# Narrower score matmuls in the chunk-level recurrence, and a shorter ScalarE/VectorE sequence for the convolution branch's layernorm and SiLU

A Trainium2 kernel in raw Bass, reviewed for correctness before it was run.

## The reference

~~~python
import jax, jax.numpy as jnp
from jax import lax
import numpy as np
D_MODEL = 1024
BATCH = 1
SEQ = 512
DEPTH = 1
HGRN_HEADS = 8
HGRN_DK = 128
HGRN_DV = 128
HGRN_WIDTH = HGRN_HEADS * HGRN_DK
HGRN_CHUNK = 64
CONV_CH = D_MODEL // 2
CONV_WIDTH = 31
N_EXPERTS = 16
N_GROUPS = 4
EXPERTS_PER_GROUP = N_EXPERTS // N_GROUPS
TOP_K = 2
EXPERT_FF = 512
IN_COLS = 4 * HGRN_WIDTH + 2 * CONV_CH + 2 * D_MODEL
EPS = 1e-6
kernel_name = "hgrn2_conformer_gated_moe_adaln"
def _rmsnorm(x, g):
    xf = x.astype(jnp.float32)
    y = xf * lax.rsqrt(jnp.mean(xf * xf, axis=-1, keepdims=True) + EPS)
    return (y * g.astype(jnp.float32)).astype(x.dtype)
def _layernorm(x, g, b):
    xf = x.astype(jnp.float32)
    mu = jnp.mean(xf, axis=-1, keepdims=True)
    var = jnp.mean(jnp.square(xf - mu), axis=-1, keepdims=True)
    y = (xf - mu) * lax.rsqrt(var + EPS)
    return (y * g.astype(jnp.float32) + b.astype(jnp.float32)).astype(x.dtype)
def _modulate(h, shift, scale):
    return h * (1.0 + scale[:, None, :]) + shift[:, None, :]
def _hgrn2_chunkwise(q, k, v, log_f):
    B, S, H, DK = q.shape
    DV = v.shape[-1]
    N, C = S // HGRN_CHUNK, HGRN_CHUNK
    def to_chunks(t):
        return t.astype(jnp.float32).reshape(B, N, C, H, t.shape[-1]).transpose(1, 0, 3, 2, 4)
    qc, kc, vc = to_chunks(q), to_chunks(k), to_chunks(v)
    bc = jnp.cumsum(to_chunks(log_f), axis=-2)
    causal = jnp.tril(jnp.ones((C, C), dtype=bool))[:, :, None]
    def step(state, inp):
        q_, k_, v_, b_ = inp
        diff = b_[:, :, :, None, :] - b_[:, :, None, :, :]
        decay = jnp.where(causal, jnp.exp(jnp.where(causal, diff, 0.0)), 0.0)
        scores = jnp.einsum('bhtk,bhsk,bhtsk->bhts', q_, k_, decay)
        o_intra = jnp.einsum('bhts,bhsv->bhtv', scores, v_)
        o_inter = jnp.einsum('bhtk,bhkv->bhtv', q_ * jnp.exp(b_), state)
        b_last = b_[:, :, -1, :]
        k_dec = k_ * jnp.exp(b_last[:, :, None, :] - b_)
        new_state = jnp.exp(b_last)[..., None] * state + jnp.einsum('bhsk,bhsv->bhkv', k_dec, v_)
        return new_state, o_intra + o_inter
    state0 = jnp.zeros((B, H, DK, DV), jnp.float32)
    _, out = lax.scan(step, state0, (qc, kc, vc, bc))
    return out.transpose(1, 0, 3, 2, 4).reshape(B, S, H, DV).astype(v.dtype)
def _token_mixer(h, w_in, lb, onorm_g, w_o_hgrn, conv_w, conv_b, ln_g, ln_b, w_o_conv, w_out):
    B, S, _ = h.shape
    proj = h @ w_in
    cuts = [HGRN_WIDTH, 2 * HGRN_WIDTH, 3 * HGRN_WIDTH, 4 * HGRN_WIDTH,
            4 * HGRN_WIDTH + CONV_CH, 4 * HGRN_WIDTH + 2 * CONV_CH,
            4 * HGRN_WIDTH + 2 * CONV_CH + D_MODEL]
    q, fz, i, og, ca, cb, gate_a, gate_b = jnp.split(proj, cuts, axis=-1)
    f = lb + (1.0 - lb) * jax.nn.sigmoid(fz.astype(jnp.float32))
    log_f = jnp.log(f)
    k = (1.0 - f).astype(h.dtype)
    hs = (B, S, HGRN_HEADS, HGRN_DK)
    o = _hgrn2_chunkwise((q * (HGRN_DK ** -0.5)).reshape(hs), k.reshape(hs),
                         jax.nn.silu(i).reshape(B, S, HGRN_HEADS, HGRN_DV), log_f.reshape(hs))
    o = _rmsnorm(o, onorm_g).reshape(B, S, HGRN_HEADS * HGRN_DV) * jax.nn.silu(og)
    y_a = o @ w_o_hgrn
    u = ca * jax.nn.sigmoid(cb)
    kern = conv_w.astype(u.dtype).reshape(CONV_WIDTH, 1, CONV_CH)
    u = lax.conv_general_dilated(u, kern, window_strides=(1,), padding=[(CONV_WIDTH - 1, 0)],
                                 dimension_numbers=('NWC', 'WIO', 'NWC'),
                                 feature_group_count=CONV_CH) + conv_b
    u = jax.nn.silu(_layernorm(u, ln_g, ln_b))
    y_b = u @ w_o_conv
    merged = jax.nn.sigmoid(gate_a) * y_a + jax.nn.sigmoid(gate_b) * y_b
    return merged @ w_out
def _moe(h, w_router, router_bias, w_gate, w_up, w_down):
    B, S, D = h.shape
    T = B * S
    hf = h.reshape(T, D)
    scores = jax.nn.sigmoid((hf @ w_router).astype(jnp.float32))
    sel = scores + router_bias.astype(jnp.float32)
    grp = sel.reshape(T, N_GROUPS, EXPERTS_PER_GROUP)
    group_score = lax.top_k(grp, 2)[0].sum(-1)
    g_idx = jnp.argmax(group_score, axis=-1)
    in_grp = jnp.take_along_axis(grp, g_idx[:, None, None], axis=1)[:, 0]
    _, loc = lax.top_k(in_grp, TOP_K)
    e_idx = g_idx[:, None] * EXPERTS_PER_GROUP + loc
    w = jnp.take_along_axis(scores, e_idx, axis=1)
    w = w / jnp.sum(w, axis=-1, keepdims=True)
    comb = jnp.einsum('tk,tke->te', w, jax.nn.one_hot(e_idx, N_EXPERTS, dtype=jnp.float32)).astype(h.dtype)
    y = jnp.zeros_like(hf)
    for e in range(N_EXPERTS):
        a = jax.nn.silu(hf @ w_gate[e]) * (hf @ w_up[e])
        y = y + comb[:, e:e + 1] * (a @ w_down[e])
    return y.reshape(B, S, D)
def setup_inputs(seed: int = 0) -> dict:
    key = jax.random.key(seed)
    ks = jax.random.split(key, 24)
    f32 = jnp.float32
    def nrm(k, shape, scale):
        return jax.random.normal(k, shape, f32) * scale
    H_DV = HGRN_HEADS * HGRN_DV
    return {
        "x": nrm(ks[0], (BATCH, SEQ, D_MODEL), 1.0),
        "c": nrm(ks[1], (BATCH, D_MODEL), 1.0),
        "w_ada": nrm(ks[2], (DEPTH, D_MODEL, 6 * D_MODEL), 0.5 * D_MODEL ** -0.5),
        "b_ada": nrm(ks[3], (DEPTH, 6 * D_MODEL), 0.02),
        "norm_mix_g": 1.0 + nrm(ks[4], (DEPTH, D_MODEL), 0.02),
        "w_in": nrm(ks[5], (DEPTH, D_MODEL, IN_COLS), D_MODEL ** -0.5),
        "hgrn_lb_logits": nrm(ks[6], (DEPTH, HGRN_WIDTH), 0.5),
        "hgrn_onorm_g": 1.0 + nrm(ks[7], (DEPTH, HGRN_HEADS, HGRN_DV), 0.02),
        "w_o_hgrn": nrm(ks[8], (DEPTH, H_DV, D_MODEL), H_DV ** -0.5),
        "conv_w": nrm(ks[9], (DEPTH, CONV_WIDTH, CONV_CH), CONV_WIDTH ** -0.5),
        "conv_b": nrm(ks[10], (DEPTH, CONV_CH), 0.02),
        "conv_ln_g": 1.0 + nrm(ks[11], (DEPTH, CONV_CH), 0.02),
        "conv_ln_b": nrm(ks[12], (DEPTH, CONV_CH), 0.02),
        "w_o_conv": nrm(ks[13], (DEPTH, CONV_CH, D_MODEL), CONV_CH ** -0.5),
        "w_out": nrm(ks[14], (DEPTH, D_MODEL, D_MODEL), D_MODEL ** -0.5),
        "norm_ffn_g": 1.0 + nrm(ks[15], (DEPTH, D_MODEL), 0.02),
        "w_router": nrm(ks[16], (D_MODEL, N_EXPERTS), D_MODEL ** -0.5),
        "router_bias": nrm(ks[17], (N_EXPERTS,), 0.01),
        "w_gate_e": nrm(ks[18], (DEPTH, N_EXPERTS, D_MODEL, EXPERT_FF), D_MODEL ** -0.5),
        "w_up_e": nrm(ks[19], (DEPTH, N_EXPERTS, D_MODEL, EXPERT_FF), D_MODEL ** -0.5),
        "w_down_e": nrm(ks[20], (DEPTH, N_EXPERTS, EXPERT_FF, D_MODEL), EXPERT_FF ** -0.5),
        "final_norm_g": 1.0 + nrm(ks[21], (D_MODEL,), 0.02),
    }
def reference(x, c, w_ada, b_ada, norm_mix_g, w_in, hgrn_lb_logits, hgrn_onorm_g, w_o_hgrn,
              conv_w, conv_b, conv_ln_g, conv_ln_b, w_o_conv, w_out, norm_ffn_g,
              w_router, router_bias, w_gate_e, w_up_e, w_down_e, final_norm_g):
    p = jax.nn.softmax(hgrn_lb_logits.astype(jnp.float32), axis=0)
    lower_bounds = jnp.cumsum(p, axis=0) - p[0:1]
    c_act = jax.nn.silu(c)
    for l in range(DEPTH):
        mod = c_act @ w_ada[l] + b_ada[l]
        sh1, sc1, g1, sh2, sc2, g2 = jnp.split(mod, 6, axis=-1)
        h = _modulate(_rmsnorm(x, norm_mix_g[l]), sh1, sc1)
        x = x + g1[:, None, :] * _token_mixer(h, w_in[l], lower_bounds[l], hgrn_onorm_g[l], w_o_hgrn[l],
                                              conv_w[l], conv_b[l], conv_ln_g[l], conv_ln_b[l],
                                              w_o_conv[l], w_out[l])
        h = _modulate(_rmsnorm(x, norm_ffn_g[l]), sh2, sc2)
        x = x + g2[:, None, :] * _moe(h, w_router, router_bias, w_gate_e[l], w_up_e[l], w_down_e[l])
    return _rmsnorm(x, final_norm_g)
_drawn_inputs = setup_inputs
def setup_inputs(seed=0):
    import zlib
    import numpy as np
    out = dict(_drawn_inputs(seed))
    spreads = {}
    factors = {'norm_mix_g': 4.899,
     'hgrn_onorm_g': 22.958,
     'conv_b': 34.136,
     'conv_ln_g': 51.424,
     'conv_ln_b': 64.0,
     'final_norm_g': 7.608,
     'norm_ffn_g': 8.0,
     'router_bias': 8.0}
    for name, (base, spread) in spreads.items():
        noise = np.random.default_rng([zlib.crc32(name.encode()), seed]).standard_normal(out[name].shape)
        drawn = base * np.exp(spread * noise) if base else spread * noise
        out[name] = __import__('jax').numpy.asarray(drawn.astype(out[name].dtype))
    for name, factor in factors.items():
        out[name] = (out[name] * factor).astype(out[name].dtype)
    return out
~~~

## The kernel before

This version passed the check below.

Parts that the change does not touch are left out, as marked.

~~~python
from contextlib import ExitStack
import concourse.bass as bass
from concourse import mybir
import numpy as np
F32 = mybir.dt.float32
F32R = mybir.dt.float32r
I32 = mybir.dt.int32
ACT = mybir.ActivationFunctionType
ALU = mybir.AluOpType
AX = mybir.AxisListType
P = 128
T = 512
D = 1024
KT = D // P
TT = T // P
QH = 4
DK = 128
QSCALE = DK ** -0.5
CC = 512
CT = CC // P
CW = 31
PADW = CW - 1
NE = 16
FF = 512
EPS = 1e-6
CHW = 256
NUNIT = QH * TT
NLEV = 7
NJ = 24
NPAIR = 2 * T
PADIDX = 1 << 14
C_C, C_BADA, C_GMIX, C_LB, C_ON = 0, 8, 24, 32, 40
C_CW, C_CB, C_LG, C_LB2, C_WR = 48, 48 + CT * CW, 52 + CT * CW, 56 + CT * CW, 60 + CT * CW
C_ALL = C_WR + KT * NE
K_ID, K_ONE, K_MD, K_MC, K_MV, K_TRI, K_IO = 0, 128, 256, 384, 512, 640, 768
K_W4, K_VAL = K_IO + P, K_IO + P + 4
K_ALL = K_VAL + 2 * TT
ADA_DVE = (4, 1, 2, 3, 7)
# ... lines 39 to 51 left out
def trunk_kernel(nc, xT, x, cols, consts, masks, w_ada, b_ada_row, w_in, w_o_hgrn, w_o_conv,
# ... lines 53 to 65 left out
    with ctx:
# ... lines 67 to 75 left out
        for r, n in (("HT", 32768), ("WRAW", 16384), ("WS", 32768), ("F", 8192), ("K", 8192),
                     ("Q", 8192), ("V", 8192), ("TOT", 8192), ("OG", 8192), ("DG", 8192),
                     ("ST", 8192), ("UACC", 4 * CT * (T + PADW) + 8192), ("CS", 16384),
                     ("ON0", 16384), ("COLS", 4 * C_ALL), ("CONST", 4 * K_ALL),
                     ("MASK", 4 * NLEV * 64), ("TMP", 4096), ("RST", 2048), ("SMALL", 1024)):
# ... lines 81 to 86 left out
        f_t = at("f_t", "F", [P, QH, T])
        k_t = at("k_t", "K", [P, QH, T])
        q_t = at("q_t", "Q", [P, QH, T])
        v_t = at("v_t", "V", [P, TT, QH * DK])
# ... lines 91 to 99 left out
        for l in range(1, NLEV + 1):
            tot.append(at(f"tot{l}", "TOT", [P, 2048 >> l], F32, off[l]))
        u_t = at("u_t", "UACC", [P, CT, T + PADW])
        usq = at("usq", "UACC", [P, CT, T])
        acc = at("acc", "UACC", [P, CT, T], F32, 4 * CT * (T + PADW))
        cs_hi = at("cs_hi", "CS", [P, CT, T], F32R)
        cs_lo = at("cs_lo", "CS", [P, CT, T], F32R, 8192)
        xt_t = at("xt_t", "ON0", [P, KT, T])
        xsq = at("xsq", "CS", [P, KT, T])
        ada_c = at("ada_c", "UACC", [P, 8, CHW], F32, 4 * CT * (T + PADW))
        ada_w = [at(f"ada_w{i}", r, [P, KT, CHW]) for i, r in
                 enumerate(("F", "K", "Q", "V", "TOT", "OG", "DG", "ST"))]
# ... lines 112 to 122 left out
        gffn = at("gffn", "TMP", [P, D])
        cols_t = at("cols_t", "COLS", [P, C_ALL])
        con_t = at("con_t", "CONST", [P, K_ALL])
        mask_t = at("mask_t", "MASK", [P, NLEV * 64], I32)
# ... lines 127 to 165 left out
        proj = ctx.enter_context(nc.psum_tensor("proj", [P, 2, 512], F32))
        pp = ctx.enter_context(nc.psum_tensor("pp", [P, 1024], F32))
        ha = ctx.enter_context(nc.psum_tensor("ha", [P, 4, 512], F32))
# ... lines 169 to 174 left out
        sem = lambda name: ctx.enter_context(nc.semaphore(name))
# ... lines 176 to 222 left out
        s_l1 = sem("ln_pe")
        s_ld = sem("ln_dve")
        s_la = sem("ln_act")
        s_ch = sem("cs_hi_done")
        s_cl = sem("cs_lo_done")
# ... lines 228 to 300 left out
        SLOT = {}
# ... lines 302 to 311 left out
        O_NORM, O_SPLIT = {}, {}
# ... lines 313 to 318 left out
        POOL_SPLITS = [steps[at_step[z]][2] + 1 for z in (("q", 4), ("q", 6), ("gb", 4), ("gb", 6))]
# ... lines 320 to 322 left out
        for (s0, s1), n in taps.items():
            for q in range(s0, s1):
                total_taps += n
                conv_upto[q] = total_taps
        assert total_taps == CW * CT
        merged_steps = [at_step[("ya", i)] for i in range(8)]
        ADA_AT = [51, 53, 55] + [q for q in range(at_step[("ga", 0)], at_step[("ya", 7)] + 1) if q % 4 != 3]
# ... lines 330 to 356 left out
        NCH = len(chunks)
        @block.sync
        def _(sp):
            sp.dma_start(cols_t[:, :], cols).then_inc(s_par, 16)
            sp.dma_start(con_t[:, :], consts).then_inc(s_par, 16)
            sp.dma_start(xt_t[:, :, :], xT.rearrange("(k p) t -> p k t", p=P)).then_inc(s_xt, 16)
# ... lines 363 to 430 left out
        def _(pe):
            def mm3(outap, a_hi, a_lo, b_hi, b_lo, first, last):
                pe.matmul(outap, a_hi, b_hi, start=first, stop=False)
                pe.matmul(outap, a_hi, b_lo, start=False, stop=False)
                return pe.matmul(outap, a_lo, b_hi, start=False, stop=last)
            pe.wait_ge(s_par, 16 * 2)
            for k in range(KT):
                pe.wait_ge(s_xsq, k + 1)
                mm = pe.matmul(pp[:, 0:T], mean_d, xsq[:, k, :], start=(k == 0), stop=(k == KT - 1))
            mm.then_inc(s_p0, 1)
            pe.wait_ge(s_ca, 1)
            for pc in (0, 4, 5, 1, 6, 2, 3, 7):
                if pc not in ADA_DVE:
                    pe.wait_ge(s_ada[pc], 16)
                else:
                    pe.wait_ge(s_ac[pc], KT)
                for j in (2 * pc, 2 * pc + 1):
                    cs = slice(P * (j % 2), P * (j % 2) + P)
                    dst = ha[:, pc % 4, 2 * (pc // 4) + j % 2:2 * (pc // 4) + j % 2 + 1]
                    if pc not in ADA_DVE:
                        for k in range(KT):
                            mm = pe.matmul(dst, ada_w[pc][:, k, cs], cact[:, k:k + 1],
                                           start=(k == 0), stop=(k == KT - 1))
                    else:
                        mm = pe.matmul(dst, ada_c[:, pc, cs], ones[:, 0:1], start=True, stop=True)
                if pc in (4, 1, 2, 7):
                    mm.then_inc(s_p0, 1)
            def level(qd, l):
                if l == 0:
                    for h in range(QH):
                        evacuated(pe, at_step[("q", 4 * qd + h)])
                    pe.wait_ge(s_dg, 4 * qd + 4)
                    if qd == 0:
                        pe.wait_ge(s_sq0, 1)
                    for u in range(NUNIT):
                        mm = pe.matmul(pp[:, u:u + 1], dg_t[:, u // TT, P * (u % TT):P * (u % TT) + P],
                                       ones[:, 0:1], start=True, stop=True)
                    mm.then_inc(s_lvl, 1)
                    return
                m = 1 << (l - 1)
                pe.wait_ge(s_st, 8 * qd + l)
                if l > 1:
                    pe.wait_ge(s_qu, NLEV * qd + l - 1)
                    pe.wait_ge(s_ku, NLEV * qd + l - 1)
                else:
                    pe.wait_ge(s_k, 4 * qd + 4)
                for u in range(NUNIT):
                    h, c = u // TT, u % TT
                    mm = pe.matmul(pp[:, 64 * u:64 * u + 64], k_t[:, h, P * c:P * c + P],
                                   tblk(q_t[:, h, P * c:P * c + P], m, 1), start=True, stop=True)
                mm.then_inc(s_lvl, 1)
            def quad_part(what, qd):
                if what == "x1":
                    pe.wait_ge(s_ku, NLEV * (qd + 1))
                    pe.wait_ge(s_md, 12)
                    if qd:
                        pe.wait_ge(s_rt, 1)
                    for c in range(3):
                        for h in range(QH):
                            mm = pe.transpose(ha[:, c, P * h:P * h + P], k_t[:, h, P * c:P * c + P], ident)
                    mm.then_inc(s_x1, 1)
                elif what == "x2":
                    pe.wait_ge(s_kd, qd + 1)
                    for i in range(4):
                        evacuated(pe, at_step[("iv", 4 * qd + i)])
                    for c in range(3):
                        for h in range(QH):
                            mm = pe.matmul(ha[:, c, P * h:P * h + P], kd_t[:, QH * c + h, :],
                                           v_t[:, c, DK * h:DK * h + DK], start=True, stop=True)
                    mm.then_inc(s_x2, 1)
                elif what == "x3":
                    pe.wait_ge(s_ss, 5 * (qd + 1))
                    pe.wait_ge(s_st, 8 * (qd + 1))
                    pe.wait_ge(s_qu, NLEV * (qd + 1))
                    for h in range(QH):
                        for c in range(TT):
                            o = ha[:, h, P * c:P * c + P]
                            mm = pe.matmul(o, v_t[:, c, DK * h:DK * h + DK], st_t[:, TT * h + c, :],
                                           start=True, stop=(c == 0))
                            if c:
                                mm = pe.matmul(o, ss_t[:, c - 1, DK * h:DK * h + DK],
                                               q_t[:, h, P * c:P * c + P], start=False, stop=True)
                    mm.then_inc(s_x3, 1)
                else:
                    pe.wait_ge(s_oc, 2 * (qd + 1))
                    for h in range(QH):
                        mm = pe.matmul(ha[:, h, :], mean_v, osq[:, h, :], start=True, stop=True)
                    mm.then_inc(s_x4, 1)
            def layernorm_part(n):
                if n == 0:
                    pe.wait_ge(s_cv, CW * CT)
                    pe.wait_ge(s_st, 16)
                else:
                    pe.wait_ge(s_la, 1)
                for ct in range(CT):
                    mm = pe.matmul(pp[:, 512 * n:512 * n + 512], mean_c, (usq if n else acc)[:, ct, :],
                                   start=(ct == 0), stop=(ct == CT - 1))
                mm.then_inc(s_l1, 1)
            def rows_part(n):
# ... lines 530 to 538 left out
            for s, (kind, tile, n, t) in enumerate(steps):
# ... lines 540 to 554 left out
                else:
                    kk = CT if kind == "yb" else KT
                    for k in range(kk):
                        if s == 0:
# ... lines 559 to 591 left out
            def logits(tt):
                pe.wait_ge(s_h2c, tt + 1)
                for k in range(KT):
                    mm = pe.matmul(pp[0:NE, P * tt:P * tt + P], cols_t[:, C_WR + NE * k:C_WR + NE * k + NE],
                                   h2T[:, k, P * tt:P * tt + P], start=(k == 0), stop=(k == KT - 1))
                return mm
# ... lines 598 to 606 left out
            for tt in range(TT):
                mm = pe.transpose(pp[:, 512 + NE * tt:512 + NE * tt + NE], sc_T[:, P * tt:P * tt + P], ident[0:NE, 0:NE])
            mm.then_inc(s_sT, 1)
            pe.wait_ge(s_dv, 1)
            chosen = rt[:, 20, :]
            pe.matmul(pp[:, 576:640], tri, chosen, start=True, stop=False)
            for t2 in range(TT - 1):
                for tt in range(t2 + 1, TT):
                    pe.matmul(pp[:, 576 + NE * tt:576 + NE * tt + NE], ones, chosen[:, NE * t2:NE * t2 + NE],
                              start=False, stop=(t2 == TT - 2))
            pe.matmul(pp[:, 640:704], ones, chosen, start=True, stop=True).then_inc(s_rk, 1)
            for c in range(2 * TT):
                pe.wait_ge(s_oh1, c + 1)
                mm = pe.matmul(pp[:, 704:704 + NJ], slot1[:, c, :], job1[:, c, :], start=(c == 0), stop=(c == 2 * TT - 1))
            mm.then_inc(s_ix, 1)
            gate_ps, up_ps = proj[:, 0, :], proj[:, 1, :]
            def tokens(i, first=False):
# ... lines 624 to 628 left out
                for k in range(KT):
                    mm = pe.transpose(pp[:, P * k:P * k + P], xg[:, P * k:P * k + P], ident)
                mm.then_inc(s_xp, 1)
            def half(i, c, ps):
# ... lines 633 to 693 left out
        def _(act):
            act.wait_ge(s_par, 16 * 2)
            act.activation(cact[:, :], cols_t[:, C_C:C_C + 8], ACT.Sigmoid).then_inc(s_cs, 1)
            act.wait_ge(s_xt, 16)
            for k in range(KT):
                act.activation(xsq[:, k, :], xt_t[:, k, :], ACT.Square).then_inc(s_xsq, 1)
            act.wait_ge(s_eps, 1)
            act.wait_ge(s_p0, 1)
            act.activation(rst[:, :], pp[:, 0:T], ACT.Sqrt, bias=eps_c[:, 0:1]).then_inc(s_sq0, 1)
            def load_table(func, n):
                if n:
# ... lines 705 to 712 left out
            for k in range(KT):
                act.wait_ge(s_md, 3 * (k // 2) + 3)
                act.wait_ge(s_rdone, k // 4 + 1)
                act.activation(h_hi[:, k, :], xt_t[:, k, :], ACT.Identity, scale=mod1[:, 8 + k:9 + k],
                               bias=mod1[:, k:k + 1]).then_inc(s_hh, 1)
            def evacuate(s, kind, tile, n, t):
                bank = proj[:, s % 2, :]
                if kind == "cb":
                    tile_ready(act, s)
                    act.activation(acc[:, tile, :], bank, ACT.Sigmoid).then_inc(s_free[s % 2], 1)
                elif kind == "fz":
                    tile_ready(act, s)
                    if tile >= QH:
                        act.wait_ge(s_qu, 1)
                        act.wait_ge(s_ku, 1)
                        act.wait_ge(s_tot, 1)
                    act.activation(f_t[:, tile % QH, :], bank, ACT.Sigmoid).then_inc(s_free[s % 2], 1)
                elif kind in ("iv", "og"):
                    tile_ready(act, s)
                    before = [q for q in tmp_no if tmp_no[q] == tmp_no[s] - 2]
                    if before:
                        evacuated(act, before[0])
                    act.activation(tmp[:, tmp_no[s] % 2, :], bank, ACT.Sigmoid).then_inc(s_sig, 1)
                elif kind == "gb":
                    tile_ready(act, s)
# ... lines 738 to 741 left out
                    else:
                        act.wait_ge(s_x1, 2)
                    act.activation(mb_t[tile // 4][:, tile % 4, :], bank, ACT.Sigmoid).then_inc(s_free[s % 2], 1)
                elif kind == "ga":
                    tile_ready(act, s)
                    if tile < 2:
                        evacuated(act, [q for q in tmp_no if tmp_no[q] == tmp_no[s] - 2][0])
                    else:
                        act.wait_ge(s_ml, tile - 1)
                    act.activation(tmp[:, tmp_no[s] % 2, :], bank, ACT.Sigmoid).then_inc(s_free[s % 2], 1)
                elif kind == "ya":
                    act.wait_ge(s_mp, tile + 1)
# ... lines 754 to 761 left out
                    for j in range(2):
                        tt, q = 2 * t + j, 2 * tile + j
                        if q >= 8:
                            act.wait_ge(s_xs, q - 7)
                        act.activation(fsq[:, CHW * (q % 4):CHW * (q % 4) + CHW] if q % 8 < 4 else
                                       fsq2[:, CHW * (q % 4):CHW * (q % 4) + CHW],
                                       x2_t[:, tt, CHW * (tile // 2):CHW * (tile // 2) + CHW], ACT.Square,
                                       accum_out=nsq[:, tt, tile // 2:tile // 2 + 1]).then_inc(s_xs, 1)
            def o_split(qd, h):
                act.wait_ge(s_oo, QH * qd + h + 1)
                if qd:
                    act.wait_ge(s_x3, 2)
                act.activation(on_hi[qd][:, h, :], o_t[:, h, :], ACT.Copy).then_inc(s_oh, 1)
            def ada_load(g):
                wa = w_ada[0].rearrange("(k p) n -> p k n", p=P)
                if g >= 2:
                    act.wait_ge(s_aa, 8 * (g - 1))
                else:
                    act.wait_ge(s_ol, 2 * QH)
                for pc in range(2):
                    col = 2 * D + CHW * (2 * (g // 2) + pc)
                    kk = slice(4 * (g % 2), 4 * (g % 2) + 4)
                    act.dma_start(ada_p[pc][:, kk, :], wa[:, kk, col:col + CHW]).then_inc(s_ap[g % 2], 16)
            def item(what):
                if what[0] == "x1":
                    act.wait_ge(s_x1, what[1] + 1)
                    act.activation(kd_t[:, :, :].rearrange("p a b -> p (a b)"),
                                   ha[:, 0:3, :].rearrange("p a b -> p (a b)"), ACT.Copy).then_inc(s_kd, 1)
                elif what[0] == "x3":
                    act.wait_ge(s_x3, what[1] + 1)
                    act.activation(o_t[:, :, :], ha[:, :, :], ACT.Copy).then_inc(s_oc, 1)
                    act.activation(osq[:, :, :], ha[:, :, :], ACT.Square).then_inc(s_oc, 1)
                elif what[0] == "x4":
                    act.wait_ge(s_x4, what[1] + 1)
                    act.activation(osq[:, :, :], ha[:, :, :], ACT.Sqrt, bias=eps_c[:, 0:1]).then_inc(s_rt, 1)
                elif what == ("ln", 0):
                    act.wait_ge(s_ld, 1)
                    act.activation(usq[:, :, :], acc[:, :, :], ACT.Square).then_inc(s_la, 1)
                elif what == ("ln", 1):
                    act.wait_ge(s_l1, 2)
                    act.wait_ge(s_rdone, 2)
                    act.activation(rst[:, :], pp[:, 512:1024], ACT.Sqrt, bias=eps_c[:, 0:1]).then_inc(s_la, 1)
                    for ct in range(CT):
                        act.wait_ge(s_ld, 3 + ct)
                        act.activation(usq[:, ct, :], acc[:, ct, :], ACT.Identity,
                                       scale=cols_t[:, C_LG + ct:C_LG + ct + 1],
                                       bias=cols_t[:, C_LB2 + ct:C_LB2 + ct + 1]).then_inc(s_la, 1)
                        act.wait_ge(s_la, 3 + 2 * ct)
                        act.activation(acc[:, ct, :], usq[:, ct, :], ACT.Sigmoid).then_inc(s_la, 1)
                    for ct in range(CT):
                        act.wait_ge(s_cz, ct + 1)
                        if ct == 0:
                            act.wait_ge(s_p0, 1)
                        act.activation(cs_hi[:, ct, :], acc[:, ct, :], ACT.Copy).then_inc(s_ch, 1)
                elif what[0] == "row":
                    act.wait_ge(s_ar, what[1] + 1)
                    act.activation(rows[:, 2 * what[1]:2 * what[1] + 2, :].rearrange("p a (b n) -> p (a b) n", b=2),
                                   ha[:, :, :], ACT.Copy).then_inc(s_rw, 1)
            for s, (kind, tile, n, t) in enumerate(steps):
                if kind == "wo" and tile == 1:
                    load_table(ACT.Sqrt, 0)
                if t == 0 and n + 1 < NCH:
                    split_hi(n + 1)
                for qd, h in O_SPLIT.get(s, ()):
                    o_split(qd, h)
                evacuate(s, kind, tile, n, t)
                for what in SLOT.get(s, ()):
                    item(what)
                for g in range(16):
                    if s == (ADA_AT[g - 2] if g >= 2 else 48):
                        ada_load(g)
            act.wait_ge(s_nr, 1)
            act.activation(nst[:, 4:8], nst[:, 0:4], ACT.Sqrt, scale=1.0 / D, bias=eps_c[:, 0:1]).then_inc(s_xs, 1)
            load_table(ACT.Sigmoid, 1)
            def esplit(j, c, first=False):
                src = expert_raw(act, j, c)
                if not first:
                    act.wait_ge(s_eu[c], j)
                act.activation(e_hi[c][:, :], src[:, :], ACT.Copy).then_inc(s_hg if c < 4 else s_hd, 1)
            def h2T_copy(tt):
                act.wait_ge(s_h2p, tt + 1)
                act.activation(h2T[:, :, P * tt:P * tt + P],
                               ha[:, 2 * (tt % 2):2 * (tt % 2) + 2, :].rearrange("p a (k n) -> p (a k) n", n=P),
                               ACT.Copy).then_inc(s_h2c, 1)
            act.wait_ge(s_tile, len(steps))
            esplit(0, 0, True)
            h2T_copy(0)
            h2T_copy(1)
            esplit(0, 1, True)
            h2T_copy(2)
            h2T_copy(3)
            esplit(0, 2, True)
            act.wait_ge(s_lg, 1)
            act.activation(sc_T[:, :], pp[0:NE, 0:T], ACT.Sigmoid).then_inc(s_sc, 1)
            load_table(ACT.Silu, 2)
            esplit(0, 3, True)
# ... lines 858 to 864 left out
            def tokens_hi(i, first=False):
                act.wait_ge(s_xp, i + 1)
                if not first:
                    act.wait_ge(s_eu[3], i)
                act.activation(he_hi[:, :], pp[:, :], ACT.Copy).then_inc(s_heh, 1)
            def act_hi(i, first=False):
                act.wait_ge(s_ad, i + 1)
# ... lines 872 to 904 left out
        def _(dve):
            dve.memset(eps_c[:, :], EPS).then_inc(s_eps, 1)
            dve.memset(u_t[:, :, 0:PADW], 0.0).then_inc(s_pad, 1)
            dve.wait_ge(s_par, 16 * 2)
            dve.tensor_tensor(lbc[:, 0:8], cols_t[:, C_LB:C_LB + 8], cols_t[:, C_LB:C_LB + 8],
                              ALU.subtract).then_inc(s_lb, 1)
            dve.wait_ge(s_lb, 1)
# ... lines 912 to 916 left out
            dve.wait_ge(s_cs, 1)
            dve.tensor_tensor(cact[:, :], cact[:, :], cols_t[:, C_C:C_C + 8], ALU.mult).then_inc(s_ca, 1)
            def ada_first(*pieces):
                for k in range(KT):
# ... lines 921 to 941 left out
            def mod_columns(i):
                dve.wait_ge(s_p0, i + 2)
                for n, q in enumerate((2 * i, 8 + 2 * i)):
                    dve.tensor_tensor(mod1[:, q:q + 2], ha[:, i, 2 * n:2 * n + 2], cols_t[:, C_BADA + q:C_BADA + q + 2],
                                      ALU.add).then_inc(s_md, 1)
                dve.wait_ge(s_md, 3 * i + 2)
                dve.scalar_tensor_tensor(mod1[:, 8 + 2 * i:10 + 2 * i], mod1[:, 8 + 2 * i:10 + 2 * i], 1.0,
                                         cols_t[:, C_GMIX + 2 * i:C_GMIX + 2 * i + 2],
                                         ALU.add, ALU.mult).then_inc(s_md, 1)
            def h_low(k):
# ... lines 952 to 966 left out
            def evacuate(s, kind, tile, n, t):
# ... lines 968 to 970 left out
                if kind == "ca":
                    evacuated(dve, at_step[("cb", tile)])
                    tile_ready(dve, s)
                    if tile == 0:
                        dve.wait_ge(s_pad, 1)
                    dve.tensor_tensor(u_t[:, tile, PADW:], bank, acc[:, tile, :], ALU.mult).then_inc(free, 1)
                elif kind == "fz":
                    evacuated(dve, s)
                    dve.tensor_scalar(f_t[:, h, :], f_t[:, h, :], lbc[:, 8 + tile:9 + tile],
                                      lbc[:, tile:tile + 1], ALU.mult, ALU.add).then_inc(s_fd, 1)
                elif kind == "q":
                    tile_ready(dve, s)
                    dve.wait_ge(s_k, tile + 1)
                    if qd:
                        dve.wait_ge(s_x3, 1)
                    dve.scalar_tensor_tensor(dg_t[:, h, :], bank, QSCALE, k_t[:, h, :],
                                             ALU.mult, ALU.mult).then_inc(s_dg, 1)
                    dve.scalar_tensor_tensor(q_t[:, h, :], bank, QSCALE, f_t[:, h, :],
# ... lines 989 to 1048 left out
            def conv(upto):
                while conv_at[0] < min(upto, CW * CT):
                    i = conv_at[0]
                    w, ct = i // CT, i % CT
                    src = u_t[:, ct, w:w + T]
                    tap = cols_t[:, C_CW + CW * ct + w:C_CW + CW * ct + w + 1]
                    if w == 0:
                        evacuated(dve, at_step[("ca", ct)])
                        dve.tensor_scalar(acc[:, ct, :], src, tap, cols_t[:, C_CB + ct:C_CB + ct + 1],
                                          ALU.mult, ALU.add).then_inc(s_cv, 1)
                    else:
                        dve.wait_ge(s_cv, i - CT + 1)
                        dve.scalar_tensor_tensor(acc[:, ct, :], src, tap, acc[:, ct, :],
                                                 ALU.mult, ALU.add).then_inc(s_cv, 1)
                    conv_at[0] += 1
            def item(what):
                if what[0] == "lev" and what[2] == 0:
# ... lines 1066 to 1069 left out
                    dve.tensor_tensor(st_t[:, :, :], ident.rearrange("p (o n) -> p o n", o=1).broadcast_to([P, NUNIT, P]),
                                      pp[:, 0:NUNIT].rearrange("p (u o) -> p u o", o=1).broadcast_to([P, NUNIT, P]),
                                      ALU.mult).then_inc(s_st, 1)
                elif what[0] == "lev":
                    qd, l = what[1], what[2]
                    m = 1 << (l - 1)
                    dve.wait_ge(s_lvl, 8 * qd + l + 1)
                    dve.wait_ge(s_st, 8 * qd + l)
                    dst = st_t[:, :, :].rearrange("p u (b two m) -> p u b two m", two=2, m=m)[:, :, :, 1, :]
                    if l == 1 and qd == 0:
                        dve.wait_ge(s_par2, 16)
                    msk = mask_t[:, 64 * (l - 1):64 * l].rearrange("p (o b m) -> p o b m", o=1, m=m)
                    dve.copy_predicated(dst, msk.broadcast_to([P, NUNIT, 64 // m, m]),
                                        pp[:, :].rearrange("p (u b m) -> p u b m", u=NUNIT, m=m)).then_inc(s_st, 1)
                    if l == 1:
                        dve.wait_ge(s_fd, 4 * qd + 4)
                    else:
                        dve.wait_ge(s_tot, NLEV * qd + l - 1)
                        dve.wait_ge(s_qu, NLEV * qd + l - 1)
                    qv = tblk(q_t[:, :, :].rearrange("p h t -> p (h t)"), m, 1)
                    tv = flat(tot[l - 1]).rearrange("p (b two) -> p b two", two=2)[:, :, 0:1]
                    dve.tensor_tensor(qv, qv, tv.broadcast_to([P, 1024 // m, m]), ALU.mult).then_inc(s_qu, 1)
                elif what[0] == "x2":
                    qd = what[1]
                    dve.wait_ge(s_x2, qd + 1)
                    dve.tensor_copy(ss_t[:, 0, :], ha[:, 0, :]).then_inc(s_ss, 1)
                    for c in (1, 2):
                        dec = tot[NLEV][:, :].rearrange("p (h c) -> p h c", c=TT)[:, :, c:c + 1]
                        dve.wait_ge(s_ss, 5 * qd + 2 * c - 1)
                        dve.tensor_tensor(ss_t[:, c, :].rearrange("p (h n) -> p h n", h=QH),
                                          ss_t[:, c - 1, :].rearrange("p (h n) -> p h n", h=QH),
                                          dec.broadcast_to([P, QH, DK]), ALU.mult).then_inc(s_ss, 1)
                        dve.wait_ge(s_ss, 5 * qd + 2 * c)
                        dve.tensor_tensor(ss_t[:, c, :], ss_t[:, c, :], ha[:, c, :], ALU.add).then_inc(s_ss, 1)
                elif what == ("ln", 0):
                    dve.wait_ge(s_l1, 1)
                    dve.tensor_tensor(acc[:, :, :], acc[:, :, :],
                                      pp[:, 0:T].rearrange("p (o t) -> p o t", o=1).broadcast_to([P, CT, T]),
                                      ALU.subtract).then_inc(s_ld, 1)
                elif what == ("ln", 1):
                    dve.wait_ge(s_la, 2)
                    dve.reciprocal(rst[:, :], rst[:, :]).then_inc(s_ld, 1)
                    dve.wait_ge(s_ld, 2)
                    for ct in range(CT):
                        dve.tensor_tensor(acc[:, ct, :], acc[:, ct, :], rst[:, :], ALU.mult).then_inc(s_ld, 1)
                    for ct in range(CT):
                        dve.wait_ge(s_la, 4 + 2 * ct)
                        dve.tensor_tensor(acc[:, ct, :], acc[:, ct, :], usq[:, ct, :], ALU.mult).then_inc(s_cz, 1)
                    for ct in range(CT):
                        dve.wait_ge(s_ch, ct + 1)
                        dve.tensor_tensor(cs_lo[:, ct, :], acc[:, ct, :], cs_hi[:, ct, :].bitcast(F32),
                                          ALU.subtract).then_inc(s_cl, 1)
            def o_norm(qd, h):
                dve.wait_ge(s_rt, qd + 1)
                dve.reciprocal(osq[:, h, :], osq[:, h, :]).then_inc(s_or, 1)
                dve.wait_ge(s_or, 2 * QH * qd + 2 * h + 1)
                g = cols_t[:, C_ON + 4 * qd + h:C_ON + 4 * qd + h + 1]
                dve.scalar_tensor_tensor(o_t[:, h, :], o_t[:, h, :], g, osq[:, h, :],
                                         ALU.mult, ALU.mult).then_inc(s_or, 1)
            def o_lo(qd, h):
                dve.wait_ge(s_oh, QH * qd + h + 1)
                dve.tensor_tensor(on_lo[qd][:, h, :], o_t[:, h, :], on_hi[qd][:, h, :].bitcast(F32),
                                  ALU.subtract).then_inc(s_ol, 1)
            def ada_half(g):
                for k in range(4):
                    for pc in range(2):
                        col = CHW * (2 * (g // 2) + pc)
                        dst = ada_acc[:, col // D, col % D:col % D + CHW]
                        if k == 0:
                            dve.wait_ge(s_ap[g % 2], 32 * (g // 2 + 1))
                            if g == 0:
                                dve.wait_ge(s_ab, 16)
                        if g % 2 or k:
                            dve.wait_ge(s_aa, 8 * g + 2 * k - 1 + pc)
                        kk = 4 * (g % 2) + k
                        dve.scalar_tensor_tensor(dst, ada_p[pc][:, kk, :], cact[:, kk:kk + 1], dst,
                                                 ALU.mult, ALU.add).then_inc(s_aa, 1)
            def merged_lo(tile):
                dve.wait_ge(s_mh, tile + 1)
                sl = tmp[:, tmp_no[at_step[("ga", tile)]] % 2, :]
                dve.tensor_tensor(m_lo[:, tile, :], sl, m_hi[:, tile, :].bitcast(F32), ALU.subtract).then_inc(s_ml, 1)
            for s, (kind, tile, n, t) in enumerate(steps):
                if t == 0 and n + 1 < NCH and n + 1 not in POOL_SPLITS:
                    split_lo(n + 1)
                for g, at_ in enumerate(ADA_AT):
                    if at_ == s:
                        ada_half(g)
                if s - 1 in merged_steps[:-1]:
                    merged_lo(steps[s - 1][1])
                evacuate(s, kind, tile, n, t)
                for qd, h in O_NORM.get(s, ()):
# ... lines 1161 to 1203 left out
            dve.wait_ge(s_sT, 1)
            scores = pp[:, 512:512 + TT * NE]
            tt_(by_tt(r(1)), by_tt(scores), rb_t[:, :].rearrange("p (o e) -> p o e", o=1).broadcast_to([P, TT, NE]), ALU.add)
            go(dve.tensor_copy(r(0), scores))
# ... lines 1208 to 1266 left out
            cnt, nb, incl, start = [r(17, 16 * a, 16 * a + 16) for a in range(4)]
            go(dve.tensor_reduce(cnt, pp[:, 640:704].rearrange("p (a e) -> p e a", a=TT), AX.X, ALU.add))
            go(dve.tensor_copy(rank, pp[:, 576:640]))
            settle()
            go(dve.tensor_scalar(nb, cnt, float(P), 1.0, ALU.is_gt, ALU.add))
# ... lines 1272 to 1308 left out
            dve.wait_ge(s_ix, 1)
            go(dve.tensor_scalar(r(27, 0, NJ), pp[:, 704:704 + NJ], 0.0, float(PADIDX + 1), ALU.is_equal, ALU.mult))
            settle()
            go(dve.scalar_tensor_tensor(idx_s[:, :], pp[:, 704:704 + NJ], -1.0, r(27, 0, NJ), ALU.add, ALU.add))
            settle()
            dve.tensor_single_scalar(idx_g[:, :], idx_s[:, :], T - 1, ALU.bitwise_and).then_inc(s_ig, 1)
            dve.memset(nst[:, 0:1], 0.0).then_inc(s_y, 1)
            elo(0, 3)
            def tokens_lo(i):
                dve.wait_ge(s_heh, i + 1)
                dve.tensor_tensor(he_lo[:, :], pp[:, :], he_hi[:, :].bitcast(F32), ALU.subtract).then_inc(s_hel, 1)
            def product(i, first=False):
                dve.wait_ge(s_sg, i + 1)
# ... lines 1322 to 1374 left out
        def _(pool):
# ... lines 1376 to 1404 left out
            for s, (kind, tile, n, t) in enumerate(steps):
                if t == 0 and n + 1 in POOL_SPLITS:
                    split_lo(n + 1)
                if kind == "fz":
                    pool.wait_ge(s_fd, tile + 1)
                    if tile >= QH:
                        pool.wait_ge(s_x1, 1)
                    pool.tensor_scalar(k_t[:, tile % QH, :], f_t[:, tile % QH, :], -1.0, 1.0,
                                       ALU.mult, ALU.add).then_inc(s_k, 1)
                    if tile % QH == QH - 1:
                        totals(tile // QH)
                for what in SLOT.get(s, ()):
                    if what[0] == "lev" and what[2] > 0:
# ... lines 1418 to 1423 left out
                        else:
                            pool.wait_ge(s_k, 4 * qd + 4)
                        kv = tblk(k_t[:, :, :].rearrange("p h t -> p (h t)"), m, 0)
                        tv = flat(tot[l - 1]).rearrange("p (b two) -> p b two", two=2)[:, :, 1:2]
                        pool.tensor_tensor(kv, kv, tv.broadcast_to([P, 1024 // m, m]), ALU.mult).then_inc(s_ku, 1)
# ... lines 1429 to 1432 left out
                if (1, QH - 1) in O_NORM.get(s, ()):
                    pool.wait_ge(s_cl, CT)
                    pool.memset(ada_acc[:, :, :], 0.0).then_inc(s_az, 1)
            def gather(i, first=False):
# ... lines 1437 to 1479 left out
def kernel(**inputs):
# ... lines 1481 to 1485 left out
    cols = np.concatenate([
        per_channel(a["c"]), per_channel(a["b_ada"][0, :2 * D]), per_channel(a["norm_mix_g"]),
        per_channel(a["hgrn_lb_logits"][0]), per_channel(a["hgrn_onorm_g"]),
        a["conv_w"][0].T.reshape(CT, P, CW).transpose(1, 0, 2).reshape(P, CT * CW),
        per_channel(a["conv_b"]), per_channel(a["conv_ln_g"]), per_channel(a["conv_ln_b"]),
        a["w_router"].reshape(KT, P, NE).transpose(1, 0, 2).reshape(P, KT * NE)], axis=1)
    one = np.ones((P, P), np.float32)
    consts = np.concatenate([np.eye(P, dtype=np.float32), one, one / D, one / CC, one / DK,
                             np.triu(one, 1), np.tile(np.arange(P, dtype=np.float32), (P, 1)),
                             np.tile(np.array([4, 3, 2, 1], np.float32), (P, 1)),
# ... lines 1496 to 1514 left out
    for name, v in feed.items():
        v = np.ascontiguousarray(v)
        arrays[f"in_{name}"] = v
        args.append(nc.dram_tensor(f"in_{name}", v.shape, mybir.dt.from_np(v.dtype), kind="ExternalInput").ap())
    args.append(nc.dram_tensor("h2_rows", (T, D), F32, kind="Internal").ap())
    args.append(nc.dram_tensor("y_rows", (NPAIR, D), F32, kind="Internal").ap())
    args.append(nc.dram_tensor("out_0", (T, D), F32, kind="ExternalOutput").ap())
# ... lines 1522 to 1525 left out
~~~

## The change

At recurrence level `l`, a key can only sit in the lower half of a block of 2m positions, so the last m keys of each 128-chunk never contribute. The score matmul therefore loads only `P - m` stationary columns and writes only that many PSUM partitions. In the layernorm tail, ScalarE now computes the sigmoid straight from the normalised value, using its scale and bias. VectorE applies the same affine in place and multiplies the two, which removes one ScalarE pass and one self-wait per channel tile.

~~~diff
--- before.py
+++ after.py
@@ -473,11 +473,12 @@
                     pe.wait_ge(s_qu, NLEV * qd + l - 1)
                     pe.wait_ge(s_ku, NLEV * qd + l - 1)
                 else:
                     pe.wait_ge(s_k, 4 * qd + 4)
+                keys = P - m
                 for u in range(NUNIT):
                     h, c = u // TT, u % TT
-                    mm = pe.matmul(pp[:, 64 * u:64 * u + 64], k_t[:, h, P * c:P * c + P],
+                    mm = pe.matmul(pp[0:keys, 64 * u:64 * u + 64], k_t[:, h, P * c:P * c + keys],
                                    tblk(q_t[:, h, P * c:P * c + P], m, 1), start=True, stop=True)
                 mm.then_inc(s_lvl, 1)
             def quad_part(what, qd):
                 if what == "x1":
@@ -802,13 +803,11 @@
                     act.wait_ge(s_rdone, 2)
                     act.activation(rst[:, :], pp[:, 512:1024], ACT.Sqrt, bias=eps_c[:, 0:1]).then_inc(s_la, 1)
                     for ct in range(CT):
                         act.wait_ge(s_ld, 3 + ct)
-                        act.activation(usq[:, ct, :], acc[:, ct, :], ACT.Identity,
+                        act.activation(usq[:, ct, :], acc[:, ct, :], ACT.Sigmoid,
                                        scale=cols_t[:, C_LG + ct:C_LG + ct + 1],
                                        bias=cols_t[:, C_LB2 + ct:C_LB2 + ct + 1]).then_inc(s_la, 1)
-                        act.wait_ge(s_la, 3 + 2 * ct)
-                        act.activation(acc[:, ct, :], usq[:, ct, :], ACT.Sigmoid).then_inc(s_la, 1)
                     for ct in range(CT):
                         act.wait_ge(s_cz, ct + 1)
                         if ct == 0:
                             act.wait_ge(s_p0, 1)
@@ -1112,9 +1111,13 @@
                     dve.wait_ge(s_ld, 2)
                     for ct in range(CT):
                         dve.tensor_tensor(acc[:, ct, :], acc[:, ct, :], rst[:, :], ALU.mult).then_inc(s_ld, 1)
                     for ct in range(CT):
-                        dve.wait_ge(s_la, 4 + 2 * ct)
+                        dve.wait_ge(s_la, 3 + ct)
+                        dve.tensor_scalar(acc[:, ct, :], acc[:, ct, :], cols_t[:, C_LG + ct:C_LG + ct + 1],
+                                          cols_t[:, C_LB2 + ct:C_LB2 + ct + 1], ALU.mult, ALU.add).then_inc(s_ld, 1)
+                    for ct in range(CT):
+                        dve.wait_ge(s_ld, 7 + ct)
                         dve.tensor_tensor(acc[:, ct, :], acc[:, ct, :], usq[:, ct, :], ALU.mult).then_inc(s_cz, 1)
                     for ct in range(CT):
                         dve.wait_ge(s_ch, ct + 1)
                         dve.tensor_tensor(cs_lo[:, ct, :], acc[:, ct, :], cs_hi[:, ct, :].bitcast(F32),
~~~

## The check

The check is the build for the chip, then a run in the instruction-level simulator with its race detector on. The run must end, and the outputs must be finite and agree with the reference within bounds. The ways it can end:

A. it passes
B. a data race: two accesses to the same memory (SBUF, PSUM or DRAM) that nothing orders, a PSUM bank conflict among them
C. a semaphore race: a wait that different increments can meet, or an increment or clear that is not ordered with a wait and can change what the wait sees
D. deadlock or hang: instructions wait on each other for ever, whether the build finds the cycle, the simulator stops, or the run times out
E. NaN or inf turns up in an output or on the way
F. wrong values: finite, but they differ from the reference by more than the check allows
G. a read of memory that was never written or still holds another tile's data, or an access out of bounds
H. the build refuses the kernel: no space, an operand or instruction that the hardware rules do not allow, or a check of the builder such as low-precision accumulation
I. the chip stops the program with an error

## The review, before the run

**1. Rows of `pp` no longer written (least trusted place).** The matmul now writes `pp[0:keys, 64 * u:64 * u + 64]` with `keys = P - m`, that is 127, 126, 124, 120, 112, 96 and 64 for l = 1..7. VectorE still reads all of `pp[:, :]` in `dve.copy_predicated(dst, msk..., pp[:, :]...)`.

At qd 0, l 1, row 127 of columns 16..511 still holds the mean-square result of `pe.matmul(pp[:, 0:T], mean_d, ...)`, which is finite. Row 127 of columns 512..1023 has no earlier writer in the visible PE code. Level 0 writes columns 0..15, the ada products go to `ha`, and the layernorm waits for `s_st` 16. That row therefore holds the simulator's NaN fill through both quads.

The question is whether the mask ever selects such a row. `dst` takes target positions in the upper half of each 2m block, and a legal key lies in the lower half of the same block. The last block's lower half is [128-2m, 128-m), so the highest legal key is 127-m, exactly `keys - 1`. If the mask admitted upper-half keys, level 2 would overwrite the entries level 1 had just placed, and the earlier version would not have passed.

The operation is a predicated copy, not a multiply by the mask, so an unselected NaN is not stored. `st_t` is fully written at level 0 by the `ident` product and stays finite. The remaining risk is a simulator check on the operands an instruction reads rather than on its result.

**2. Matmul legality and accumulation bits.** The stationary slice `k_t[:, h, P * c:P * c + keys]` has the same width as the output's partition count, and the output starts at partition 0. Narrow fp32 outputs already exist (`pp[0:NE, ...]`). Every level matmul is `start=True, stop=True`. Later groups on `pp` also open with `start=True`, so untouched quadrants at keys = 64 or 96 leave no bits that matter.

**3. Order on `pp`.** PE waits `s_st >= 8*qd + l` before each of levels 1..7, and VectorE waits `s_lvl >= 8*qd + l + 1` before reading. Neither wait moved. Writing fewer rows adds no conflict, and the layernorm's write still follows `s_st` 16.

**4. `s_la` counts.** The square gives 1, the square root gives 2, and the four sigmoids give 3..6. VectorE waits `s_la, 3 + ct`, i.e. 3..6, which matches. PE's wait for 1 still holds. No visible wait asks for the former total of 10; a wait in a left-out line would hang, which is a small residual risk.

**5. `s_ld` counts.** Subtract gives 1, reciprocal 2, the normalising multiplies 3..6 and the new affine 7..10. ScalarE waits `3 + ct` and the final multiply waits `7 + ct`. All increments come from VectorE in program order.

**6. In-place `acc`.** ScalarE reads `acc[:, ct, :]` after `s_ld >= 3 + ct` and signals 3+ct on `s_la`. VectorE overwrites that tile only after that signal, so the read is finished. The same signal also proves VectorE's own multiply landed. The product waits for the affine's increment, and `usq` is covered by the earlier `s_la` wait. `cs_hi` follows `s_cz`, and `cs_lo` follows `s_ch`.

**7. `usq` reuse and later memory.** ScalarE overwrites `usq` after `s_l1 >= 2`, so PE has finished reading the squares. Pool's `ada_acc` memset still waits `s_cl, CT`, which follows all uses of `acc` and `usq`.

**8. Progress.** All four VectorE multiplies are issued before VectorE waits on any sigmoid, and ScalarE needs only those multiplies. There is no cycle.

**9. Numerics.** The old form was z·sigmoid(z) with z = g·n + b, and the new one is the same. VectorE rounds between multiply and add where ScalarE fuses, a difference of fp32 rounding size. Two fp32 pointer scalars in `tensor_scalar` with mult and add are already used by the convolution's first tap.

Chances: A 70%, B 3%, C 2%, D 4%, E 9%, F 3%, G 7%, H 2%, I 0%.

Forecast: A

## The result

The version read memory that it had not written, or went out of bounds.

~~~text
RuntimeError: Attempt to read data for psum tensor pp (id: 2) accessed memory that's partially uninitialized
~~~

## The repair

A later version passed the same check. Against the failing version:

~~~diff
--- before.py
+++ after.py
@@ -468,19 +468,19 @@
                     mm.then_inc(s_lvl, 1)
                     return
                 m = 1 << (l - 1)
                 pe.wait_ge(s_st, 8 * qd + l)
                 if l > 1:
                     pe.wait_ge(s_qu, NLEV * qd + l - 1)
                     pe.wait_ge(s_ku, NLEV * qd + l - 1)
                 else:
                     pe.wait_ge(s_k, 4 * qd + 4)
-                keys = P - m
+                keys = P - m if m >= 16 else P
                 for u in range(NUNIT):
                     h, c = u // TT, u % TT
                     mm = pe.matmul(pp[0:keys, 64 * u:64 * u + 64], k_t[:, h, P * c:P * c + keys],
                                    tblk(q_t[:, h, P * c:P * c + P], m, 1), start=True, stop=True)
                 mm.then_inc(s_lvl, 1)
             def quad_part(what, qd):
                 if what == "x1":
                     pe.wait_ge(s_ku, NLEV * (qd + 1))
                     pe.wait_ge(s_md, 12)
~~~

## Why

**The lines.** The change sets `keys = P - m` and lets the level matmul write `pp[0:keys, 64 * u:64 * u + 64]`. The consumer was not narrowed. VectorE still runs `dve.copy_predicated(dst, msk.broadcast_to(...), pp[:, :].rearrange("p (u b m) -> p u b m", u=NUNIT, m=m))`, whose data operand is all 128 partitions and all 1024 columns of `pp`.

**The arithmetic.** For l = 1..7, m is 1, 2, 4, 8, 16, 32, 64, so `keys` is 127, 126, 124, 120, 112, 96, 64. At quad 0, level 1, the 16 units cover columns 0..1023 but only partitions 0..126. Partition 127 then depends on earlier writers of `pp`:

- The mean-square matmul writes `pp[:, 0:T]`, which is columns 0..511 on all partitions.
- Level 0 writes `pp[:, u:u + 1]` for 16 units, which is columns 0..15.
- The ada products go to `ha`.
- The layernorm matmuls that fill columns 512..1023 come later, because PE issues them behind its wait for `s_st` 16, after the last level of the second quad.

Partition 127 of columns 512..1023, that is 512 fp32 words, has no visible earlier writer. It belongs to units 8..15 (h = 2 and 3). The level-1 read includes these words, and the simulator reports that `pp` is "partially uninitialized". Only partition 127 was exposed: partition 126, which level 2 drops, was written by level 1.

**Before the change** each of levels 1..7 wrote all 128 partitions of all 1024 columns, so the full read was covered.

**The repair.** `keys = P - m if m >= 16 else P` gives 128 for levels 1..4. The first level of the first quad therefore writes every word of `pp` before VectorE's first whole-tensor read. Levels 5..7 still write 112, 96 and 64 partitions, and VectorE still reads all 128. The remaining partitions hold products left by earlier levels, written and finite.

The uninitialised read is really gone, but the reader stays wider than the writer and still relies on the mask at levels 5..7. That the repaired version passes supports the view that the mask takes nothing from the last m rows there. Had it taken such rows, older products would have entered `st_t`.

For initialisation alone, a full write at level 1 would be enough (not run). Cutting `dst`, the mask and the `pp` operand to `[0:keys]` would remove the dependence on leftover rows (not run).

**Not involved.** The sigmoid with scale and bias, the in-place affine on `acc`, and the new `s_la` and `s_ld` waits are untouched by the repair and are part of a version that passes.

**Not settled.** The message names the tensor but not the instruction. The predicated copy at quad 0, level 1 is the first visible read that reaches columns 512..1023, and the repair fits that. The choice of 16 as the threshold is not explained by the check. Nothing shows whether the failing version's output would have been right, since the run stopped at the read.

## On a chip

Probably only the checker objects: the Trainium skill's page "PSUM — Partial Sum Buffer" says PSUM keeps whatever earlier use left there and a fresh process reads 0.0, so VectorE would read old bytes without an error. The leftover rows do no harm as long as the predicated copy drops the last m rows at every level. That rests on the key arithmetic, because the lines that build the mask are not shown and the failing version was not run on a chip.

## The review in hindsight

The review found the cause and chose another letter. It named the buffer, the level, partition 127 and columns 512..1023, and said that this row "holds the simulator's NaN fill".

The step that was made to carry too much is "The operation is a predicated copy, not a multiply by the mask, so an unselected NaN is not stored." Nothing shows that sentence to be false. It answers whether the bad value reaches `st_t`. It does not answer whether the bytes are read. The review then left "a simulator check on the operands an instruction reads rather than on its result" as a residual risk and gave G 7%, judging without a line of code that the predicate would probably excuse the operand.

The code decides it before any run. The third argument is `pp[:, :]`, with no narrowing to `keys`, so the instruction's access pattern includes partition 127 whatever the mask holds. With no visible earlier writer of that row in columns 512..1023, that is a read of unwritten memory as far as the printed lines go, and G should have been the forecast.

The counts of `s_la` and `s_ld` and the order on `acc` and `usq` were judged sound, and the repaired version passes with those lines unchanged. The matmul shapes were judged sound too; of the narrowed ones, the passing run covers 112, 96 and 64, since the repair restores 128 at levels 1..4.

## What to carry to other kernels

When a producer is narrowed, narrow every consumer's access pattern with it, or show both that an earlier write covers the rest of what the consumer reads and that those leftover values cannot reach the result. A mask in a predicated copy guards the result and not the read: the simulator here refused a read of `pp` that held unwritten words, and the copy's operand is the visible read that fits. For a buffer reused over levels, examine the first trip by itself, since later trips may be covered by what earlier ones left.
